# A change to a kernel

A Trainium2 kernel in raw Bass. Each change is traced through the code before it is run; then its result is given, and at the end why.

## The inputs

From the reference program:

~~~python
D_MODEL = 1024
BATCH = 1
SEQ = 256
DEPTH = 1
SB_HEADS = 8
SB_HEAD_DIM = 64
SB_WIDTH = SB_HEADS * SB_HEAD_DIM
SB_BLOCK = 128
POOL_WINDOWS = (2, 4, 8, 16)
POOL_GROUPS = 4
POOL_GROUP_DIM = 64
POOL_WIDTH = POOL_GROUPS * POOL_GROUP_DIM
GM_GROUPS = 4
GM_GROUP_DIM = 64
GM_WIDTH = GM_GROUPS * GM_GROUP_DIM
GM_CHUNK = 128
N_BRANCH = 3
D_FF = 4 * D_MODEL
RMS_EPS = 1e-6
IN_SIZES = (SB_WIDTH, SB_WIDTH, SB_WIDTH, POOL_WIDTH, GM_WIDTH, GM_WIDTH, N_BRANCH * D_MODEL)
D_IN = sum(IN_SIZES)
IN_SPLITS = tuple(int(s) for s in np.cumsum(IN_SIZES)[:-1])
DEPTH_2 = 2
N_MIXERS = 2
N_CONV_LAYERS = (DEPTH_2 + 1) // 2
N_ATTN_LAYERS = DEPTH_2 // 2
N_HEADS = 16
HEAD_DIM = D_MODEL // N_HEADS
MOBA_BLOCK = 256
MOBA_TOP_K = 3
Q_CHUNK = 64
CONV_WIDTH = 31
D_FF_2 = 4 * D_MODEL
N_MOD = 6
EPS = 1e-6
_drawn_inputs = setup_inputs
def setup_inputs(seed=0):
    out = dict(first_inputs(seed))
    for name, value in second_inputs(seed + 1).items():
        if name != "x":
            out[name + "_2"] = value
    return out
def setup_inputs(seed=0):
    import zlib
    import numpy as np
    out = dict(_drawn_inputs(seed))
    spreads = {}
    factors = {'gm_gain': 4.664,
     'b_spatial': 3.01,
     'mix_norm_g_2': 3.805,
     'conv_b_in_2': 8.0,
     'conv_dw_b_2': 8.0,
     'conv_ln_g_2': 4.692,
     'conv_ln_b_2': 8.0,
     'conv_b_out_2': 8.0,
     'attn_q_norm_g_2': 8.0,
     'attn_k_norm_g_2': 8.0}
    for name, (base, spread) in spreads.items():
        noise = np.random.default_rng([zlib.crc32(name.encode()), seed]).standard_normal(out[name].shape)
        drawn = base * np.exp(spread * noise) if base else spread * noise
        out[name] = __import__('jax').numpy.asarray(drawn.astype(out[name].dtype))
    for name, factor in factors.items():
        out[name] = (out[name] * factor).astype(out[name].dtype)
    return out
~~~

## The kernel

This version passes the check below. Parts that the changes do not touch are left out, as marked.

~~~python
from contextlib import ExitStack
import numpy as np
import concourse.bass as bass
from concourse import mybir
ALU = mybir.AluOpType
ACT = mybir.ActivationFunctionType
AX = mybir.AxisListType
F32 = mybir.dt.float32
F32R = mybir.dt.float32r
I32 = mybir.dt.int32
P = 128
SEQ = 256
TT = SEQ // P
D = 1024
KT = D // P
# ... lines 16 to 31 left out
U_MLP = (29, 73, 121)
# ... lines 33 to 71 left out
def build_kernel(nc, x, w_in, w_pool, pool_scale, gm_gain, w_spatial, b_spatial, w_br_sb, w_br_pool,
# ... lines 73 to 78 left out
    with ctx:
# ... lines 80 to 97 left out
        hTh = place("hTh", [P, KT, SEQ], F32R)
        hTl = place("hTl", [P, KT, SEQ], F32R)
# ... lines 100 to 102 left out
        modT = place("modT", [P, 96])
# ... lines 104 to 110 left out
        big = area("big", 33600)
# ... lines 112 to 114 left out
        ada_raw = ada_area("ada_raw", 0, [P, 2, 4, 512])
        ada_acc = acc_area("ada_acc", 0, [P, 512])
        pool_mean = acc_area("pool_mean", 0, [P, 2, SEQ])
        row_a = row_area("row_a", 0, [P, D])
        row_b = row_area("row_b", 4096, [P, D])
# ... lines 120 to 122 left out
        row_s = big("row_s", 11264, [P, SEQ])
        y_tmp = big("y_tmp", 12288, [P, D])
# ... lines 125 to 130 stand in the diff
        gate = big("gate", 0, [P, 6, TT, 512])
        qT = big("qT", 24576, [P, 4, SEQ])
# ... lines 133 to 154 left out
        csg = row_area("csg", 4096, [P, 2, 2, SEQ])
# ... lines 156 to 158 left out
        mid_acc = [hid_area("mid_acc0", 8192, [P, 512]), ada_acc]
# ... lines 160 to 166 left out
        ps = ctx.enter_context(nc.psum_tensor("ps", [P, 8, 512], F32))
        ident = cst[:, C_ID:C_ID + P]
        ones = cst[:, C_ONE:C_ONE + P]
        tri = cst[:, C_TRI:C_TRI + P]
        m01 = cst[:, C_M01:C_M01 + P]
        keep = cst[:, C_KEEP:C_KEEP + P]
# ... lines 173 to 178 left out
        def sem(name):
            return ctx.enter_context(nc.semaphore(name))
# ... lines 181 to 186 left out
        ada_step = sem("ada_step")
        ada_cols = sem("ada_cols")
        ada_kept = sem("ada_kept")
# ... lines 190 to 210 left out
        mod_ok = sem("mod_ok")
        x_ver = sem("x_ver")
# ... lines 213 to 221 left out
        rstd_row = sem("rstd_row")
        whole_made = sem("whole_made")
# ... lines 224 to 227 left out
        first_relu = sem("first_relu")
# ... lines 229 to 236 stand in the diff
        gelu_done = sem("gelu_done")
# ... lines 238 to 276 left out
        cs_ln = sem("cs_ln")
# ... lines 278 to 323 left out
        def unit_w(pe, u, j, act_h, act_l, k0, bank, first, nk=4):
            slot = slot_of(u, j)
            pe.wait_ge(lo_made, u + 1)
            wh = hi[:, slot].rearrange("p (k n) -> p k n", k=nk)
            wl = lo[:, slot].rearrange("p (k n) -> p k n", k=nk)
            for k4 in range(0, nk, 4):
                for ct in range(UNIT // nk // P):
                    o = ps[:, bank + ct // 2, (ct % 2) * SEQ:(ct % 2 + 1) * SEQ]
                    c = slice(ct * P, (ct + 1) * P)
                    for k in range(k4, k4 + 4):
                        mm(pe, o, wh[:, k, c], act_h[:, k0 + k], first and k == 0 and ct % 2 == 0)
                        mm(pe, o, wh[:, k, c], act_l[:, k0 + k])
                        last = mm(pe, o, wl[:, k, c], act_h[:, k0 + k])
            last.then_inc(used, 1)
        def unit_w_by_k(pe, units, k0, banks, fill, nk=4):
            tiles = UNIT // nk // P
            for u in units:
                if fill:
                    pe.wait_ge(lo_made, u + 1)
            def products(w, act, k, u, bank, start=False):
                wk = w[:, slot_of(u, None)].rearrange("p (k n) -> p k n", k=nk)[:, k]
                for ct in range(tiles):
                    o = ps[:, bank + ct // 2, (ct % 2) * SEQ:(ct % 2 + 1) * SEQ]
                    last = mm(pe, o, wk[:, ct * P:(ct + 1) * P], act[:, k0 + k], start and ct % 2 == 0)
                return last
            for k in range(nk):
                if not fill:
                    first_lo_pe(pe, k0 + k)
                pe.wait_ge(hT_hi, 8 * fill + k0 + k + 1)
                for u, bank in zip(units, banks):
                    products(hi, hTh, k, u, bank, k0 == 0 and k == 0)
                    products(lo, hTh, k, u, bank)
                pe.wait_ge(hT_lo, 8 * fill + k0 + k + 1)
                for u, bank in zip(units, banks):
                    last = products(hi, hTl, k, u, bank)
                    if k == nk - 1:
                        last.then_inc(used, 1)
# ... lines 361 to 378 left out
        def unit_x(pe, u, j, act_h, act_l, k0, outs, first, nk=4, cols=512, final=False, need=None, tail=None):
# ... lines 380 to 419 left out
        def branch_tile(pe, c, tt):
# ... lines 421 to 425 left out
            for k in range(4):
                mm(pe, o, hidh[:, k, t], wh[:, k], k == 0)
# ... lines 428 to 436 stand in the diff
        def x_transposes(pe, norm, ks, tt):
# ... lines 438 to 448 left out
        def merged_act(act, fill, c):
            for k in range(4 * c, 4 * c + 4):
                act.wait_ge(tr_done, 4 * fill + k // 2 + 1)
                nc.scalar.activation(hTh[:, k], tr_bank(k), ACT.Identity, bias=0.0,
                                     scale=1.0).then_inc(hT_hi, 1)
# ... lines 454 to 476 left out
        def hT_act(act, norm, bias=None):
# ... lines 478 to 493 left out
        def hT_dve(dve, norm, b, scale, bias=None):
# ... lines 495 to 553 left out
        def ss_col(post, c, tt=0, n=1):
            at = 4 * post + 2 * c + tt
            return stat[:, at:at + n]
        def rstd_col(post, tt=0, n=1):
            at = 8 + 2 * post + tt
            return stat[:, at:at + n]
        def first_col(post, tt, n=1):
            at = 32 + 2 * post + tt
            return stat[:, at:at + n]
        PART_SS = stat[:, 36:37]
# ... lines 564 to 570 left out
        def first_sum_dve(dve, post, tt):
            nc.vector.tensor_scalar(first_col(post, tt), ss_col(post, 0, tt), EPS, None,
                                    ALU.add).then_inc(first_sums, 1)
# ... lines 574 to 580 left out
        def newton_dve(dve, root, post, tt):
            y, at = rstd_col(post, tt), 16 + 2 * post + tt
            a = stat[:, at:at + 1]
            dve.wait_ge(guess_ok, root + tt + 1)
# ... lines 585 to 591 stand in the diff
            root = NORM_ROOT[norm]
            if norm == 0:
                act.wait_ge(x_in[0], 16)
            if norm <= 2:
                for tt in range(TT):
                    for c in range(2 - tt):
                        if norm:
                            act.wait_ge((x_half, x_ver)[c], 2 * (norm - 1) + tt + 1)
                        elif tt:
                            act.wait_ge(x_in[1], 16)
                        square_x(tt, c)
                    if tt == (norm > 0):
                        act.wait_ge(ss_act, SS_BEFORE[norm] + 2)
                        root_act(act, root, 0, 0)
            else:
                nc.scalar.preload_act_table_set(LN_EXP)
                act_step(act, free - 2)
                act.wait_ge(x_half, 2 * norm)
                square_x(0, 0)
                square_x(1, 0)
                act.wait_ge(x_ver, 2 * norm - 1)
                square_x(0, 1)
                act.wait_ge(ss_act, SS_BEFORE[norm] + 3)
                root_act(act, root, 0, 0)
                act.wait_ge(x_part, norm - 2)
                nc.scalar.activation(junk_act[:, 1, 1, 0:SEQ], X[:, 1, 512:768], ACT.Square,
                                     scale=D ** -0.5, accum_out=PART_SS).then_inc(ss_act, 1)
            act.wait_ge(last_square, norm + 1)
# ... lines 620 to 631 stand in the diff
            if norm <= 2:
                if norm:
                    dve.wait_ge(x_ver, 2 * norm)
                for tt in range(TT):
                    dve.wait_ge(ss_act, SS_BEFORE[norm] + (1, 3)[tt])
                    first_sum_dve(dve, 0, tt)
                    if tt == 0:
                        square_last(dve, 512)
            else:
                dve.wait_ge(ss_act, SS_BEFORE[norm] + 4)
                dve.wait_ge(first_sums, root + 1)
                nc.vector.scalar_tensor_tensor(out=first_col(0, 1), in0=ss_col(0, 0, 1), scalar=EPS,
                                               in1=PART_SS, op0=ALU.add, op1=ALU.add).then_inc(first_sums, 1)
                dve.wait_ge(x_ver, 2 * norm)
                square_last(dve, SEQ)
            y, v, a = rstd_col(0, 0, TT), stat[:, 24:26], stat[:, 16:18]
# ... lines 648 to 653 stand in the diff
            dve.wait_ge(guess_ok, root + 2)
            link(dve, nc.vector.tensor_tensor(a, y, y, ALU.mult))
            link(dve, nc.vector.scalar_tensor_tensor(out=a, in0=a, scalar=-0.5, in1=v, op0=ALU.mult,
                                                     op1=ALU.mult))
            nc.vector.scalar_tensor_tensor(out=y, in0=a, scalar=1.5, in1=y, op0=ALU.add,
                                           op1=ALU.mult).then_inc(rstd_ok, 1)
        def dve_inc(s, n=1):
            nc.vector.sem_inc(s, n)
        def stay_warm(n, bank=7, by=None):
            for _ in range(n):
                nc.tensor.matmul(ps[:, bank, 0:P], ident if by is None else by, ident if by is None else by,
                                 start=True, stop=True)
        def norm_pe(pe, norm, between=None):
            early, late = range(KT // 2), range(KT // 2, KT)
            if norm == 0:
                for tt in range(TT):
                    pe.wait_ge(x_in[tt], 16)
                    x_transposes(pe, norm, range(KT), tt)
                between()
# ... lines 673 to 681 stand in the diff
                    pe.wait_ge(x_ver, 2 * (norm - 1) + tt + 1)
                    x_transposes(pe, norm, late, tt)
# ... lines 684 to 690 stand in the diff
                            ada_sum(pe, ADA_HEAD[1][0], bank=7)
# ... lines 692 to 696 left out
        def y_bank(tt, c, base=0):
# ... lines 698 to 744 left out
        def gated_dve(dve, which, last, row, scale=None, base=0, between=lambda: None):
            for tt, c in QUARTERS[:3]:
# ... lines 747 to 749 left out
                nc.vector.tensor_tensor(x, x, y, ALU.add).then_inc((x_half, x_ver)[c], 1)
            if scale is not None:
                dve.wait_ge(ss_act, SS_BEFORE[which + 1] + 1)
                first_sum_dve(dve, 0, 0)
            dve.wait_ge(tile1_half, which - 1)
            y, x = y_half(1, 1), halves(X, 1)[1]
            link(dve, nc.vector.tensor_tensor(y, y_bank(1, 1, base), row[:, 512:D], ALU.mult))
            nc.vector.tensor_tensor(x, x, y, ALU.add).then_inc(x_part, 1)
            dve.wait_ge(used, last + 1)
            y, x = y[:, 0:SEQ], X[:, 1, 768:D]
            dve.wait_ge(x_part, which - 1)
            link(dve, nc.vector.tensor_tensor(y, ps[:, TAIL_BANK[which], 0:SEQ], row[:, 768:D], ALU.mult))
# ... lines 762 to 785 stand in the diff
                nc.tensor.matmul(ps[:, b, 0:2], zero_r[:], zero_r[:, 0:2], start=True, stop=False,
# ... lines 787 to 791 left out
            def second(par_, u, j, chunk, after=(None, None), final=False):
                pe.wait_ge(hid_lo, chunk)
                for h in range(2):
                    unit_x(pe, u + h, j + h, hid(hidh, par_), hid(hidl, par_), 0,
                           lambda tt, c, h=h: y_bank(tt, h), False, final=final and h == 1,
# ... lines 797 to 825 stand in the diff
                nc.scalar.activation(relu[:], ps[:, bank:bank + 2].rearrange("p b n -> p (b n)"),
                                     ACT.Relu).then_inc(done, 1)
            def hi_of(par_, chunk):
                act.wait_ge(sq_done, chunk + 1)
                nc.scalar.activation(hid(hidh, par_).rearrange("p k n -> p (k n)"), sqr[:],
                                     ACT.Copy).then_inc(hid_hi, 1)
            act_step(act, u0)
            act.wait_ge(used, u0 + 2)
# ... lines 834 to 836 left out
            def body(u, s, js, chunk):
                for j in js:
                    if j % 4 == 1 and j < len(js) - 1:
                        act.wait_ge(used, u + (j + 1))
                        relu_of(4, relu_done)
                    act_step(act, u + j, j=s + j)
                    if j % 4 == 1 and j < len(js) - 1:
                        hi_of(1 - j // 4, chunk + j // 4)
# ... lines 845 to 852 stand in the diff
                if free:
                    pool.wait_ge(hid_lo, chunk)
                nc.gpsimd.tensor_tensor(sqr[:], relu[:], relu[:], ALU.mult).then_inc(sq_done, 1)
            square(8 * m, m > 0, (first_relu, m + 1))
# ... lines 857 to 869 stand in the diff
        def mid_load(pool, q, h):
            at = 2 * q + h
            _, layer, c = ADA_MID[q]
            pool.wait_ge(ada_step, STEPS_BEFORE_MID + 4 * at - (0 if at else 4))
            src = rows3(ada_w_2[layer])[:, 4 * h:4 * h + 4, c * 512:c * 512 + 512]
            pool.dma_start(ada_raw[:, 0], src).then_inc(mid_landed, 16)
        def ada_load(sp, chunk, h):
            number, layer, c = chunk
            sp.wait_ge(ada_step, number * 8 + (4 * h + 4))
            src = rows3(ada_w_2[layer])[:, 4 * h:4 * h + 4, bass.ds(c * 512, 512)]
            sp.dma_start(ada_raw[:, h], src).then_inc(ada_landed[h], 16)
# ... lines 881 to 906 stand in the diff
            for h in range(2):
# ... lines 908 to 914 stand in the diff
            u0 = U_MLP[m]
            def lo_of(par_, chunk):
                dve.wait_ge(hid_hi, chunk + 1)
# ... lines 918 to 920 left out
# ... lines 921 to 940 stand in the diff
                if j == 3:
                    ada_unit(dve, ADA_LAST[m][0], 1, skip(m))
                dve_step(dve, u0 + 26 + j)
# ... lines 944 to 954 stand in the diff
            def first(n, j, c, h):
                load(sp, n, v1[:, 4 * h:4 * h + 4, bass.ds(c * 512, 512)], j)
            def second(n, j, c, h):
                load(sp, n, v2[:, bass.ds(c * 4, 4), h * 512:h * 512 + 512], j)
# ... lines 959 to 961 left out
            if m == 1:
                sp.wait_ge(ada_step, 8 + 8 * MID_PAST)
            for h in range(2):
                ada_load(sp, ADA_HEAD[m], h)
            for h in range(2):
# ... lines 967 to 979 stand in the diff
        ada_bT = par("ada_b", 0, 96)
        qsq = big("qsq", 24576, [P, TT, 512])
# ... lines 982 to 987 left out
        def mod_shift(layer, vec, k):
            return modT[:, (layer * 6 + vec) * 8 + k:(layer * 6 + vec) * 8 + k + 1]
        def mod_scale(layer, vec, k):
            return mod_shift(layer, vec + 1, k)
# ... lines 992 to 1001 left out
        def conv_lo(dve, k):
            dve.wait_ge(cs_y, k + 1)
# ... lines 1004 to 1009 stand in the diff
            return ps[:, bank:bank + 2]
# ... lines 1011 to 1014 left out
        def row(v, n=D):
            return v.partition_broadcast(P)
# ... lines 1017 to 1131 left out
        def _(pe):
# ... lines 1133 to 1258 left out
            def square_by_rows(first, b):
                for h in range(2):
                    for c in range(2):
                        unit_x(pe, first + 2 * h + c, None, hTh, hTl, 4 * h,
                               lambda tt, _, c=c: y_bank(tt, c), h == 0, need=8 * b if c == 0 else None,
# ... lines 1264 to 1273 left out
            def conv_in(c):
                if c >= 2:
# ... lines 1276 to 1285 stand in the diff
                    pe.wait_ge(sel_made, 2 * c + kk + 1)
# ... lines 1287 to 1291 left out
            def moments(c):
# ... lines 1293 to 1295 left out
                for k in (2 * c, 2 * c + 1):
                    pe.wait_ge(cs_sq, k + 1)
                    last = mm(pe, ps[:, 4, SEQ:2 * SEQ], ones, cxc[:, k])
# ... lines 1299 to 1308 stand in the diff
            pe.wait_ge(conv_kept, 2)
# ... lines 1310 to 1312 left out
            conv(1)
# ... lines 1314 to 1326 stand in the diff
            norm_pe(pe, 4)
            def qkv(c, between=lambda: None):
                if 2 <= c < 4:
                    pe.wait_ge(qk_kept, c - 1)
                for h in range(2):
                    if c == 0:
                        unit_x_by_k(pe, U_QKV + h, 4 * h, lambda tt: ps[:, tt], 6)
                        continue
                    unit_x(pe, U_QKV + 2 * c + h, None, hTh, hTl, 4 * h,
                           lambda tt, _: ps[:, QKV_BANK[c] + tt], h == 0)
                    if h == 0:
                        between()
# ... lines 1339 to 1351 left out
            def qk_transposes(src, which):
                pe.wait_ge(qk_n, which + 1)
                for f in range(4):
                    for k in (2 * f, 2 * f + 1):
                        for tt in range(TT):
                            at = (k % 2) * SEQ + tt * P
# ... lines 1358 to 1371 stand in the diff
            pe.wait_ge(qk_kept, 4)
# ... lines 1373 to 1435 left out
        def _(act):
# ... lines 1437 to 1519 left out
            norm_act(act, 1, U_OUT + 4)
# ... lines 1521 to 1528 stand in the diff
                act_step(act, U_CIN + 2 * c)
                act.wait_ge(used, U_CIN + 2 * c + 2)
# ... lines 1531 to 1541 stand in the diff
                        nc.scalar.activation(cacc[:, k], ps[:, 4, k * SEQ:(k + 1) * SEQ], ACT.Identity,
                                             bias=par("conv_dw_b", k)).then_inc(conv_kept, 1)
            nc.scalar.preload_act_table_set(LN_EXP)
            act.wait_ge(first_sum, 1)
            nc.scalar.activation(cmean[:], ps[:, 4, 0:SEQ], ACT.Copy, scale=1.0 / SEQ).then_inc(first_mean, 1)
# ... lines 1547 to 1551 left out
            nc.scalar.activation(ctmp[:], ps[:, 4, 0:SEQ], ACT.Square, scale=1.0 / D).then_inc(shift_ok, 1)
            nc.scalar.activation(cshift[:], ps[:, 4, 0:SEQ], ACT.Copy, scale=1.0 / D).then_inc(shift_ok, 1)
            act.wait_ge(var_ok, 2)
            link_act(act, nc.scalar.activation(crstd[:], cvar[:], ACT.Ln))
            nc.scalar.activation(crstd[:], crstd[:], ACT.Exp, scale=-0.5).then_inc(ln_guess, 1)
            nc.scalar.preload_act_table_set(SILUS)
            for k in range(KT + 1):
                if k < KT:
                    act.wait_ge(cs_ln, k + 1)
                    nc.scalar.activation(cxc[:, k], cxc[:, k], ACT.Silu,
                                         bias=par("conv_ln_b", k)).then_inc(cs_y, 1)
                if k:
                    act.wait_ge(cs_y, k)
                    nc.scalar.activation(hTh[:, k - 1], cxc[:, k - 1], ACT.Copy).then_inc(hT_hi, 1)
            for u in range(U_COUT, U_COUT + 2):
                act_step(act, u)
# ... lines 1568 to 1576 stand in the diff
                nc.scalar.activation(qsq[:], pair(QKV_BANK[c]), ACT.Square).then_inc(qk_sq, 1)
                copy_qkv(c)
            def copy_qkv(c):
                dst = (Qs, Ks, Vs)[c // 2]
                nc.scalar.activation(dst[:, :, (c % 2) * 512:(c % 2 + 1) * 512], pair(QKV_BANK[c]),
                                     ACT.Copy).then_inc(qk_kept, 1)
            def keep_T(dst, which):
                for f in range(4):
                    act.wait_ge(qk_tr, 4 * which + f + 1)
                    nc.scalar.activation(dst[:, 2 * f:2 * f + 2].rearrange("p k n -> p (k n)"),
                                         ps[:, QK_BANK[which][f]], ACT.Copy,
                                         scale=qk_gain[:, which:which + 1]).then_inc(qk_T, 1)
            def pair_exps(k):
                act.wait_ge(s_max, k + 1)
                for j, (i, c) in enumerate(softmax_rows):
                    a = aS[:, k % 4, i, c]
# ... lines 1593 to 1599 stand in the diff
            act_step(act, U_QKV + 8)
# ... lines 1601 to 1630 left out
        def _(dve):
# ... lines 1632 to 1775 left out
            def mod_scales(layer, vec):
                sc = (layer * 6 + vec + 1) * 8
                g = par("mix_g" if vec == 0 else "mlp_g", 8 * layer, 8)
                link(dve, nc.vector.scalar_tensor_tensor(out=modT[:, sc:sc + 8], in0=modT[:, sc:sc + 8],
                                                         scalar=1.0, in1=g, op0=ALU.add, op1=ALU.mult))
                dve_inc(mod_ok)
# ... lines 1782 to 1790 stand in the diff
            link(dve, nc.vector.memset(u_pad[:, :, :, PAD + SEQ:], 0.0))
            def glu(c):
                if c >= 2:
                    dve.wait_ge(*taps_in(c - 2))
                for i in range(2):
# ... lines 1796 to 1802 stand in the diff
                dve_step(dve, U_CIN + 2 * c)
# ... lines 1804 to 1810 left out
            for k in range(KT):
                if k < 2:
                    nc.vector.tensor_tensor(cacc[:, k], cacc[:, k], cmean[:], ALU.subtract).then_inc(cs_xc, 1)
                else:
                    dve.wait_ge(conv_pe, 2 * (k // 2) + 2)
                    nc.vector.scalar_tensor_tensor(
                        out=cacc[:, k], in0=ps[:, 4 + k // 2, (k % 2) * SEQ:(k % 2 + 1) * SEQ],
                        scalar=par("conv_dw_b", k), in1=cmean[:], op0=ALU.add,
# ... lines 1819 to 1826 stand in the diff
# ... lines 1827 to 1839 left out
            for k in range(KT + 2):
                if k < KT:
# ... lines 1842 to 1844 left out
                    dve.wait_ge(cs_xc, KT + k + 1)
                    nc.vector.scalar_tensor_tensor(out=cxc[:, k], in0=cacc[:, k],
                                                   scalar=par("conv_ln_g", k), in1=crstd[:],
# ... lines 1848 to 1865 stand in the diff
# ... lines 1866 to 1868 left out
                nc.vector.tensor_reduce(stat[:, 64 + 16 * c:80 + 16 * c].rearrange("p (t h) -> p t h", t=TT),
                                        qsq[:].rearrange("p t (h d) -> p t h d", d=HD), AX.X,
                                        ALU.add).then_inc(qk_ss, 1)
# ... lines 1872 to 1921 left out
# ... lines 1922 to 1932 stand in the diff
# ... lines 1933 to 1939 left out
            pool.wait_ge(ada_kept, 2 + 1)
# ... lines 1941 to 1951 left out
            pool.wait_ge(o_lo, 8)
# ... lines 1953 to 1958 stand in the diff
            pool.wait_ge(ada_step, STEPS_BEFORE_MID)
# ... lines 1960 to 1972 left out
# ... lines 1973 to 1986 stand in the diff
                    a = aS[:, k % 4, :, c]
                    y = s_col(k, 12 + 2 * j, 2).unsqueeze(2).broadcast_to([P, 2, c.stop - c.start])
# ... lines 1989 to 2011 left out
~~~

## The check

Each version is built for the chip and then run in the instruction-level simulator with its race detector on. The run must end, and the outputs must be finite and agree with the reference within bounds. A version can fail by a data race, a semaphore race, a deadlock, NaN or inf, wrong values, a read of memory that it has not written, or a refusal by the build. The simulator fills memory that was never written with NaN and refuses most reads of bytes that still belong to an earlier tile.

## Change 1, to the kernel above

~~~diff
--- before.py
+++ after.py
@@ -125,6 +125,7 @@
         relu = big("relu", 16384, [P, 4 * SEQ])
         sqr = big("sqr", 20480, [P, 4 * SEQ])
         whole = big("whole", 24576, [P, KT, SEQ])
+        ada_four = big("ada_four", 24576, [P, 4 * 512])
         prow = big("prow", 16384, [P, 2, P])
         dwrow = big("dwrow", 24576, [P, 2, P])
         wsrow = big("wsrow", 18432, [P, 4, P])
@@ -229,8 +230,7 @@
         sq_done = sem("sq_done")
         hid_hi = sem("hid_hi")
         hid_lo = sem("hid_lo")
-        row_bc = sem("row_bc")
-        row_kept = sem("row_kept")
+        bias_in = sem("bias_in")
         qkv_kept = sem("qkv_kept")
         kT_kept = sem("kT_kept")
         p_kept = sem("p_kept")
@@ -428,9 +428,9 @@
                 mm(pe, o, hidl[:, k, t], wh[:, k])
                 last = mm(pe, o, hidh[:, k, t], wl[:, k])
             last.then_inc(sb_tile if tt == 0 else used, 1)
-        NORM_BANKS = ((4, 5, 6, 7), (4, 5, 0, 1), (4, 5, 6, 7), (4, 5, 0, 1), (4, 6, 7, 2), (0, 1, 2, 4))
-        ROW_BANK = (3, 3, 3, 3, 3, 5)
-        WARM_BANK = (2, 6, 2, 2, 5, 3)
+        NORM_BANKS = ((4, 5, 6, 7), (4, 5, 0, 1), (4, 5, 0, 1), (4, 5, 0, 1), (4, 6, 7, 2), (0, 1, 2, 4))
+        ROW_BANK = (3, 3, 6, 3, 3, 5)
+        WARM_BANK = (2, 6, 6, 2, 5, 3)
         TAIL_BANK = (None, None, 6, 5, 3, 5)
         def tr_bank(k, banks=(4, 5, 6, 7)):
             return ps[:, banks[k // 2], (k % 2) * SEQ:(k % 2 + 1) * SEQ]
@@ -585,7 +585,7 @@
             link(dve, nc.vector.scalar_tensor_tensor(out=a, in0=y, scalar=half_col(post, tt), in1=y, op0=ALU.mult,
                                                      op1=ALU.mult))
             link(dve, nc.vector.scalar_tensor_tensor(out=y, in0=a, scalar=1.5, in1=y, op0=ALU.add, op1=ALU.mult))
-        def norm_act(act, norm, free, bias=None):
+        def norm_act(act, norm, free, bias=None, scales=0):
             def square_x(tt, c):
                 nc.scalar.activation(junk_act[:, tt, c], halves(X, tt)[c], ACT.Square,
                                      scale=D ** -0.5, accum_out=ss_col(0, c, tt)).then_inc(ss_act, 1)
@@ -620,12 +620,14 @@
             root_act(act, root, 0, 1)
             if free:
                 act_step(act, free - 1)
+            if scales:
+                act.wait_ge(mod_ok, scales)
             hT_act(act, norm, bias)
         def square_last(dve, n):
             x = X[:, 1, D - n:D]
             nc.vector.scalar_tensor_tensor(out=junk_dve[:, 0:n], in0=x, scalar=1.0 / D, in1=x, op0=ALU.mult,
                                            op1=ALU.mult, accum_out=ss_col(0, 1, 1)).then_inc(last_square, 1)
-        def norm_dve(dve, norm, scale=None, between=lambda: None):
+        def norm_dve(dve, norm, scale=None, between=lambda: None, scales=lambda: None):
             root = NORM_ROOT[norm]
             if norm == 0:
                 dve.wait_ge(x_in[1], 16)
@@ -648,6 +650,7 @@
             dve.wait_ge(last_square, norm + 1)
             dve.wait_ge(first_sums, root + 2)
             link(dve, nc.vector.tensor_tensor(v, ss_col(0, 1, 0, TT), first_col(0, 0, TT), ALU.add))
+            scales()
             if norm:
                 first_scaled(dve, norm, scale)
             between()
@@ -673,9 +676,11 @@
             elif norm <= 2:
                 if norm == 1:
                     ada_sum(pe, ADA_HEAD[0][0], bank=7)
-                stay_warm((2, 6)[norm - 1], bank=(6, 4)[norm - 1])
+                    stay_warm(2, bank=6)
+                else:
+                    four_sums(pe)
                 for tt in range(TT):
-                    if tt:
+                    if tt and norm == 1:
                         stay_warm(5, bank=WARM_BANK[norm])
                     pe.wait_ge(x_half, 2 * (norm - 1) + tt + 1)
                     x_transposes(pe, norm, early, tt)
@@ -684,7 +689,7 @@
                 stay_warm(6, bank=WARM_BANK[norm])
             else:
                 if norm == 4:
-                    pe.wait_ge(row_kept, 2)
+                    pe.wait_ge(ada_kept, event(ADA_LAST[1][0]) + 2)
                 for ks, done in ((early, x_half), (late, x_ver)):
                     for tt in range(TT):
                         if norm == 3 and done is x_ver and tt:
@@ -762,24 +767,36 @@
             nc.vector.tensor_tensor(x, x, y, ALU.add).then_inc(x_ver, 1)
             if scale is not None:
                 norm_dve(dve, which + 1, scale, between)
-        def gate_row(pe, layer, i):
-            pe.wait_ge(ada_kept, (11, 21, 22, 24)[2 * layer + i] + 1)
-            for k in range(KT):
-                m = layer * 48 + (2, 5)[i] * 8 + k
-                last = nc.tensor.matmul(ps[:, 6 + k // 4, (k % 4) * P:(k % 4 + 1) * P],
-                                        modT[:, m:m + 1].broadcast_to([P, P]), ident,
+        def event(number):
+            if not isinstance(number, int):
+                return number + -3
+            return number - (0, 4, 3)[(number > 2) + (number > 10)]
+        FOUR = 7
+        def gate_row(pe, number):
+            pe.wait_ge(ada_step, number * 8 + 16)
+            pe.wait_ge(ada_kept, event(number) + 1)
+            nc.tensor.matmul(ps[:, 7], ones, ada_acc[:], start=True, stop=True).then_inc(ada_cols, 1)
+        def keep_row(dve, number, biases, row, half):
+            dve.wait_ge(ada_cols, event(number) + 1)
+            dve.wait_ge(bias_in, 16 * biases)
+            r = row[:, 512 * half:512 * half + 512]
+            nc.vector.tensor_tensor(r, ps[:, 7], r, ALU.add).then_inc(ada_kept, 1)
+        def four_sums(pe):
+            pe.wait_ge(ada_kept, FOUR + 1)
+            for q in range(16):
+                last = nc.tensor.matmul(ps[:, 7, q:q + 1], ada_four[:, q * P:(q + 1) * P], ones[:, 0:1],
                                         start=True, stop=True)
-            last.then_inc(row_bc, 1)
-        def keep_row(act, layer, i):
-            act.wait_ge(row_bc, 2 * layer + i + 1)
-            nc.scalar.activation((row_a, row_b)[i][:], pair(6).rearrange("p b n -> p (b n)"),
-                                 ACT.Copy).then_inc(row_kept, 1)
+            last.then_inc(ada_cols, 1)
+        def keep_four(dve):
+            dve.wait_ge(ada_cols, FOUR + 1)
+            nc.vector.tensor_tensor(modT[:, 0:16], ps[:, 7, 0:16], ada_bT[:, 0:16], ALU.add).then_inc(ada_kept, 1)
+            dve.wait_ge(ada_kept, FOUR + 2)
         def hid(t, c):
             return t[:, 4 * (c % 2):4 * (c % 2) + 4]
         def mlp_pe(pe, m):
             u0 = U_MLP[m]
             if m < 2:
-                pe.wait_ge(ada_kept, ADA_HEAD[m][0] + 2)
+                pe.wait_ge(ada_kept, event(ADA_HEAD[m][0]) + 2)
             for h in range(2):
                 unit_w_by_k(pe, [u0 + h], 4 * h, [6], (2, 5, 8)[m])
             for b in range(4):
@@ -797,29 +814,27 @@
                            tail=TAIL_BANK[2 * m + 1] if final and h == 1 else None)
                     if after[h] is not None:
                         after[h]()
-            def two_chunks(i, numbers):
+            def two_chunks(i, sums):
                 n, s = 8 * i + (u0 + 2), u0 + 2
                 first(n, s, 2 * i + (7 * m + 1))
                 second(0, n + 2, s + 2, 2 * i + (8 * m + 1))
-                if numbers:
-                    ada_sum(pe, numbers[0])
+                if sums:
+                    sums[0]()
                 first(n + 4, s + 4, 2 * i + (7 * m + 2))
                 second(1, n + 6, s + 6, 2 * i + (8 * m + 2))
-                if len(numbers) > 1:
-                    ada_sum(pe, numbers[1])
-            with nc.tensor.Fori(0, 3 if m < 2 else 2, 1) as i:
-                two_chunks(i, [chunk[0] for chunk in ada_loop(m, i)] if m < 2 else [])
-            if m == 2:
-                two_chunks(2, [ADA_HEAD[m][0]])
-            n = u0 + 26
+                if len(sums) > 1:
+                    sums[1]()
+            def columns(number):
+                return lambda: ada_sum(pe, number)
+            def gate(number):
+                return lambda: gate_row(pe, number)
+            with nc.tensor.Fori(0, 2, 1) as i:
+                two_chunks(i, [columns(chunk[0]) for chunk in ada_loop(m, i)] if m == 1 else [])
+            two_chunks(2, [gate(chunk[0]) for chunk in ada_loop(m, 2)] if m < 2 else [gate(ADA_HEAD[m][0])])
+            n, of = u0 + 26, (columns, gate, gate)[m]
             first(n, n, 7 * m + 7)
-            second(0, n + 2, n + 2, 8 * m + 7,
-                   (lambda: ada_sum(pe, ADA_TAIL[m][0]), (lambda: gate_row(pe, m - 1, 1)) if m else None))
-            def last_sum():
-                if m:
-                    pe.wait_ge(row_kept, 2)
-                ada_sum(pe, ADA_LAST[m][0])
-            second(1, n + 4, n + 4, 8 * m + 8, (last_sum if m < 2 else None, None), final=True)
+            second(0, n + 2, n + 2, 8 * m + 7, (of(ADA_TAIL[m][0]), None))
+            second(1, n + 4, n + 4, 8 * m + 8, (of(ADA_LAST[m][0]) if m < 2 else None, None), final=True)
         def mlp_act(act, m):
             u0 = U_MLP[m]
             def relu_of(bank, done):
@@ -845,8 +860,6 @@
             with nc.scalar.Fori(0, 3, 1) as i:
                 body(8 * i + (u0 + 2), u0 + 2, range(8), 2 * i + (8 * m + 1))
             body(u0 + 26, u0 + 26, range(4) if m < 2 else range(3), 8 * m + 7)
-            if m:
-                keep_row(act, m - 1, 1)
         def mlp_pool(pool, m):
             def square(chunk, free, done):
                 pool.wait_ge(*done)
@@ -857,13 +870,15 @@
             with nc.gpsimd.Fori(1, 8, 1) as c:
                 square(c + 8 * m, True, (relu_done, c + (7 * m + 1)))
         ADA_IN = [(0, 0, 6), (1, 0, 7)]
-        ADA_MID = [(11, 0, 11), (12, 1, 6)]
-        ADA_HEAD = ((2, 0, 8), (13, 1, 7), (22, 1, 10))
-        ADA_TAIL = ((9, 0, 9), (20, 1, 8), (23, 1, 11))
-        ADA_LAST = ((10, 0, 10), (21, 1, 9))
+        ADA_MID = [(11, 1, 7), (12, 1, 8)]
+        ADA_HEAD = ((2, 0, 8), (13, 1, 9), (22, 1, 10))
+        ADA_TAIL = ((9, 0, 9), (20, 1, 4), (23, 1, 11))
+        ADA_LAST = ((10, 1, 6), (21, 1, 5))
         MID_FIRST, MID_PAST = ADA_MID[0][0], ADA_MID[0][0] + len(ADA_MID)
         STEPS_BEFORE_MID = 8 + 8 * MID_FIRST
         def ada_loop(m, i):
+            if m == 1 and isinstance(i, int):
+                return [(18, 0, 10), (19, 0, 11)]
             return [(2 * i + (11 * m + 3 + q), m, 2 * i + q) for q in range(2)]
         def skip(m):
             return len(ADA_MID) if m else 0
@@ -881,26 +896,26 @@
         def ada_sum(pe, number, acc=None, bank=6):
             acc = ada_acc if acc is None else acc
             pe.wait_ge(ada_step, number * 8 + 16)
-            pe.wait_ge(ada_kept, number + 1)
+            pe.wait_ge(ada_kept, event(number) + 1)
             for q in range(4):
                 last = nc.tensor.matmul(ps[:, bank, q:q + 1], acc[:, q * P:(q + 1) * P],
                                         ones[:, 0:1], start=True, stop=True)
             last.then_inc(ada_cols, 1)
-        def ada_unit(dve, number, h, skipped=0):
+        def ada_unit(dve, number, h, skipped=0, acc=None):
             dve.wait_ge(ada_landed[h], (number - skipped) * 16 + 16)
-            ada_half(dve, number, h, ada_raw[:, h], ada_acc)
+            ada_half(dve, number, h, ada_raw[:, h], ada_acc[:] if acc is None else acc)
         def mid_unit(dve, q, h):
             dve.wait_ge(mid_landed, 16 * (2 * q + h + 1))
-            ada_half(dve, ADA_MID[q][0], h, ada_raw[:, 0], mid_acc[q])
+            ada_half(dve, ADA_MID[q][0], h, ada_raw[:, 0], mid_acc[q][:])
         def ada_half(dve, number, h, rows, acc):
             for k in range(4):
                 step = number * 8 + (8 + 4 * h + k)
                 w, s = rows[:, k], cond[:, 4 * h + k:4 * h + k + 1]
                 if h == 0 and k == 0:
-                    ins = nc.vector.tensor_scalar(acc[:], w, s, None, ALU.mult)
+                    ins = nc.vector.tensor_scalar(acc, w, s, None, ALU.mult)
                 else:
                     dve.wait_ge(ada_step, step)
-                    ins = nc.vector.scalar_tensor_tensor(out=acc[:], in0=w, scalar=s, in1=acc[:],
+                    ins = nc.vector.scalar_tensor_tensor(out=acc, in0=w, scalar=s, in1=acc,
                                                          op0=ALU.mult, op1=ALU.add)
                 ins.then_inc(ada_step, 1)
         def late_steps(dve, last):
@@ -908,7 +923,7 @@
                 dve_step(dve, last - 1 + h)
         def ada_keep(dve, chunk, bank=6):
             number, layer, c = chunk
-            dve.wait_ge(ada_cols, number + 1)
+            dve.wait_ge(ada_cols, event(number) + 1)
             at = bass.ds(c * 4 + 48 * layer, 4)
             nc.vector.tensor_tensor(modT[:, at], ps[:, bank, 0:4], ada_bT[:, at], ALU.add).then_inc(ada_kept, 1)
         def mlp_dve(dve, m):
@@ -921,20 +936,27 @@
             dve_step(dve, u0)
             dve_step(dve, u0 + 1)
             lo_of(0, 8 * m)
-            def body(u, s, js, chunk, ada):
+            def body(u, s, js, chunk, ada, keep=None, acc=lambda c: None):
                 for j in js:
                     if j // 4 < len(ada) and j % 2 == 0:
-                        ada_unit(dve, ada[j // 4][0], j // 2 % 2, skip(m))
+                        number, _, c = ada[j // 4]
+                        ada_unit(dve, number, j // 2 % 2, skip(m), acc(c))
                     dve_step(dve, u + j, j=s + j)
                     if j % 4 == 1:
                         lo_of(1 - j // 4, chunk + j // 4)
-                    if j // 4 < len(ada) and j % 4 == 3:
-                        ada_keep(dve, ada[j // 4])
-            with nc.vector.Fori(0, 3 if m < 2 else 2, 1) as i:
-                body(8 * i + (u0 + 2), u0 + 2, range(8), 2 * i + (8 * m + 1),
-                     ada_loop(m, i) if m < 2 else [])
-            if m == 2:
-                body(16 + (u0 + 2), u0 + 2, range(8), 4 + (8 * m + 1), [ADA_HEAD[m]])
+                    if keep is not None and j // 4 < len(ada) and j % 4 == 3:
+                        keep(ada[j // 4])
+            def keep_gate(chunk):
+                number, layer, c = chunk
+                keep_row(dve, number, BIASES[m, c], (row_a, row_b)[c > 5], c % 2)
+            def columns(chunk):
+                ada_keep(dve, chunk)
+            with nc.vector.Fori(0, 2, 1) as i:
+                body(8 * i + (u0 + 2), u0 + 2, range(8), 2 * i + (8 * m + 1), ada_loop(m, i) if m < 2 else [],
+                     columns if m else None, (lambda c: None) if m else (lambda c: ada_four[:, bass.ds(c * 512, 512)]))
+            body(16 + (u0 + 2), u0 + 2, range(8), 4 + (8 * m + 1), ada_loop(m, 2) if m < 2 else [ADA_HEAD[m]],
+                 keep_gate)
+            keep_late = keep_gate if m else columns
             for j in range(4 if m < 2 else 3):
                 if j < 2:
                     ada_unit(dve, ADA_TAIL[m][0], j, skip(m))
@@ -944,11 +966,14 @@
                 if j == 1:
                     lo_of(1, 8 * m + 7)
                 if j == 2:
-                    ada_keep(dve, ADA_TAIL[m])
+                    keep_late(ADA_TAIL[m])
                     if m < 2:
                         ada_unit(dve, ADA_LAST[m][0], 0, skip(m))
             if m < 2:
-                ada_keep(dve, ADA_LAST[m])
+                keep_late(ADA_LAST[m])
+        BIASES = {(0, 4): 1, (0, 5): 1, (1, 10): 2, (1, 11): 2, (1, 4): 3, (1, 5): 3, (2, 10): 4, (2, 11): 4}
+        def bias_row(pool, row_, layer, vec):
+            pool.dma_start(row_[:], row(ada_b_2[layer, vec * D:vec * D + D])).then_inc(bias_in, 16)
         def mlp_sp(sp, m, w1, w2, ada_free):
             u0 = U_MLP[m]
             v1, v2 = rows3(w1), rows3(w2)
@@ -967,13 +992,16 @@
                 first(u0 + 2 + h, u0 + 2 + h, 1, h)
             for h in range(2):
                 second(u0 + 4 + h, u0 + 4 + h, 0, h)
-            with nc.sync.Fori(0, 3, 1) as i:
+            def two_chunks(i):
                 n, s = 8 * i + (u0 + 6), u0 + 6
                 for j in range(8):
                     c = 2 * i + (2, 1, 3, 2)[j // 2]
                     (first, second)[j // 2 % 2](n + j, s + j, c, j % 2)
                     if m < 2 and j % 2 == 0:
                         ada_load(sp, ada_loop(m, i)[j // 4], j // 2 % 2)
+            with nc.sync.Fori(0, 2, 1) as i:
+                two_chunks(i)
+            two_chunks(2)
             for h in range(2):
                 second(u0 + 30 + h, u0 + 30 + h, 7, h)
                 ada_load(sp, ADA_TAIL[m], h)
@@ -1004,6 +1032,8 @@
             dve.wait_ge(hT_hi, 32 + k + 1)
             nc.vector.tensor_tensor(hTl[:, k], cxc[:, k], hTh[:, k].bitcast(F32),
                                     ALU.subtract).then_inc(hT_lo, 1)
+        def cin_bank(c):
+            return 2 - 2 * (c % 2)
         def chunk_bank(g):
             return 2 * (g % 2)
         def pair(bank):
@@ -1276,10 +1306,10 @@
                     pe.wait_ge(u_ok, 2 * (c - 1))
                 units = [U_CIN + 2 * c + h for h in range(2)]
                 if c == 0:
-                    unit_w_by_k(pe, units, 0, [chunk_bank(c), chunk_bank(c) + 1], 3, nk=8)
+                    unit_w_by_k(pe, units, 0, [cin_bank(c), cin_bank(c) + 1], 3, nk=8)
                     return
                 for h in range(2):
-                    unit_w(pe, units[h], None, hTh, hTl, 0, chunk_bank(c) + h, True, nk=8)
+                    unit_w(pe, units[h], None, hTh, hTl, 0, cin_bank(c) + h, True, nk=8)
             def conv(c):
                 pe.wait_ge(*taps_in(c))
                 for kk in range(2):
@@ -1299,10 +1329,8 @@
                 return last
             norm_pe(pe, 2)
             conv_in(0)
-            gate_row(pe, 0, 0)
             conv_in(1)
             conv_in(2)
-            pe.wait_ge(row_kept, 1)
             ada_sum(pe, ADA_MID[0][0], mid_acc[0], 7)
             conv(0)
             conv_in(3)
@@ -1314,13 +1342,13 @@
             pe.wait_ge(first_mean, 1)
             moments(0)
             conv(2)
-            ada_sum(pe, ADA_MID[1][0], mid_acc[1], 7)
             moments(1)
-            pe.wait_ge(ada_kept, MID_FIRST + 2 + 1)
+            pe.wait_ge(ada_kept, event(ADA_MID[0][0]) + 2)
             conv(3)
             moments(2)
             moments(3).then_inc(cs_sum, 1)
-            stay_warm(30)
+            ada_sum(pe, ADA_MID[1][0], mid_acc[1], 7)
+            stay_warm(26, bank=2)
             square_by_rows(U_COUT, 4)
             norm_pe(pe, 3)
             mlp_pe(pe, 1)
@@ -1358,14 +1386,11 @@
                             last = nc.tensor.transpose(ps[:, QK_BANK[which][f], at:at + P],
                                                        src[:, tt, k * P:(k + 1) * P], ident)
                     last.then_inc(qk_tr, 1)
-            def first_unit_done():
-                gate_row(pe, 1, 0)
             def q_transposes():
                 pe.wait_ge(qk_kept, 3)
                 qk_transposes(Qs, 0)
             qkv(0)
-            qkv(1, first_unit_done)
-            pe.wait_ge(row_kept, 3)
+            qkv(1)
             qkv(2)
             qkv(3)
             qkv(4, q_transposes)
@@ -1521,8 +1546,7 @@
             mlp_act(act, 0)
             post_act(act, 1, U_MLP[0] + 31)
             def mod_norm(norm, free, layer, vec):
-                act.wait_ge(mod_ok, norm - 1)
-                norm_act(act, norm, free, lambda k: mod_shift(layer, vec, k))
+                norm_act(act, norm, free, lambda k: mod_shift(layer, vec, k), norm - 1)
             mod_norm(2, U_CIN, 0, 0)
             nc.scalar.preload_act_table_set(SIGMOIDS)
             for c in range(4):
@@ -1531,11 +1555,9 @@
                 for i in range(2):
                     if c >= 2:
                         act.wait_ge(u_ok, 2 * (c - 2) + i + 1)
-                    nc.scalar.activation(csg[:, c % 2, i], ps[:, chunk_bank(c) + 1, i * SEQ:(i + 1) * SEQ],
+                    nc.scalar.activation(csg[:, c % 2, i], ps[:, cin_bank(c) + 1, i * SEQ:(i + 1) * SEQ],
                                          ACT.Sigmoid, bias=par("conv_b_in", 8 + 2 * c + i)).then_inc(glu_sig, 1)
                 act_step(act, U_CIN + 2 * c + 1)
-                if c == 0:
-                    keep_row(act, 0, 0)
                 if c == 2:
                     act.wait_ge(conv_pe, 2)
                     for k in range(2):
@@ -1568,9 +1590,8 @@
             mod_norm(3, U_COUT + 4, 0, 3)
             mlp_act(act, 1)
             mod_norm(4, U_QKV, 1, 0)
-            def keep_qkv(c, between=lambda: None):
+            def keep_qkv(c):
                 act_step(act, U_QKV + 2 * c)
-                between()
                 act_step(act, U_QKV + 2 * c + 1)
                 if c:
                     act.wait_ge(qk_ss, c)
@@ -1593,7 +1614,7 @@
                     nc.scalar.activation(a, a, ACT.Exp, scale=SCALE, bias=s_col(k, 4 + j, 1),
                                          accum_out=s_col(k, 8 + j, 1)).then_inc(s_exp, 1)
             keep_qkv(0)
-            keep_qkv(1, lambda: keep_row(act, 1, 0))
+            keep_qkv(1)
             keep_qkv(2)
             keep_qkv(3)
             act.wait_ge(qk_gain_in, 64)
@@ -1782,9 +1803,11 @@
             def mod_hT(norm, b, layer, vec, last):
                 hT_dve(dve, norm, b, lambda k: mod_scale(layer, vec, k), lambda k: mod_shift(layer, vec, k))
                 late_steps(dve, last)
-            mod_scales(0, 0)
+            def first_scales():
+                keep_four(dve)
+                mod_scales(0, 0)
             post_dve(dve, 1, U_MLP[0] + 31, row_b)
-            norm_dve(dve, 2, lambda k: mod_scale(0, 0, k))
+            norm_dve(dve, 2, lambda k: mod_scale(0, 0, k), scales=first_scales)
             mod_hT(2, 3, 0, 0, U_MLP[0] + 31)
             dve.wait_ge(tr_done, 16)
             link(dve, nc.vector.memset(u_pad[:, :, :, 0:PAD], 0.0))
@@ -1796,7 +1819,7 @@
                     dve.wait_ge(glu_sig, 2 * c + i + 1)
                     nc.vector.scalar_tensor_tensor(
                         out=u_pad[:, c % 2, i, PAD:PAD + SEQ],
-                        in0=ps[:, chunk_bank(c), i * SEQ:(i + 1) * SEQ],
+                        in0=ps[:, cin_bank(c), i * SEQ:(i + 1) * SEQ],
                         scalar=par("conv_b_in", 2 * c + i), in1=csg[:, c % 2, i], op0=ALU.add,
                         op1=ALU.mult).then_inc(u_ok, 1)
             for c in range(CHUNKS):
@@ -1819,8 +1842,6 @@
                         op1=ALU.subtract).then_inc(cs_xc, 1)
                 if k == 1:
                     mid_unit(dve, 1, 1)
-                if k == 3:
-                    ada_keep(dve, ADA_MID[1], 7)
             dve.wait_ge(cs_sum, 1)
             nc.vector.tensor_scalar(cvar[:], ps[:, 4, SEQ:2 * SEQ], 1.0 / D, EPS, ALU.mult,
                                     ALU.add).then_inc(var_ok, 1)
@@ -1848,18 +1869,19 @@
                                                    op0=ALU.mult, op1=ALU.mult).then_inc(cs_ln, 1)
                 if k >= 2:
                     conv_lo(dve, k - 2)
+            ada_keep(dve, ADA_MID[1], 7)
             for h in range(2):
                 ada_unit(dve, ADA_HEAD[1][0], h, skip(1))
                 dve_step(dve, U_COUT + h, turn=h == 0)
             dve.wait_ge(pool_x, 1)
-            dve.wait_ge(row_kept, 1)
+            dve.wait_ge(ada_kept, event(8) + 2)
             mod_scales(0, 3)
             gated_dve(dve, 2, U_COUT + 3, row_a, lambda k: mod_scale(0, 3, k),
                       between=lambda: ada_keep(dve, ADA_HEAD[1], 7))
             mod_hT(3, 5, 0, 3, U_COUT + 3)
             mlp_dve(dve, 1)
             mod_scales(1, 0)
-            dve.wait_ge(row_kept, 2)
+            dve.wait_ge(ada_kept, event(19) + 2)
             gated_dve(dve, 3, U_MLP[1] + 31, row_b, lambda k: mod_scale(1, 0, k))
             mod_hT(4, 6, 1, 0, U_MLP[1] + 31)
             for c in range(4):
@@ -1922,11 +1944,11 @@
             for u in range(U_WO, U_WO + 2):
                 dve_step(dve, u, turn=u == U_WO)
             mod_scales(1, 3)
-            dve.wait_ge(row_kept, 3)
+            dve.wait_ge(ada_kept, event(21) + 2)
             gated_dve(dve, 4, U_WO + 3, row_a, lambda k: mod_scale(1, 3, k), base=4)
             mod_hT(5, 8, 1, 3, U_WO + 3)
             mlp_dve(dve, 2)
-            dve.wait_ge(row_kept, 4)
+            dve.wait_ge(ada_kept, event(23) + 2)
             gated_dve(dve, 5, U_MLP[2] + 31, row_b)
         @block.gpsimd
         def _(pool):
@@ -1953,6 +1975,8 @@
             pool.dma_start(row_a[:], row(g_mix_post[0])).then_inc(row_a_in, 16)
             pool.dma_start(row_b[:], row(g_ff_post[0])).then_inc(row_b_in, 16)
             pool.dma_start(row_c[:], row(conv_b_out_2[0])).then_inc(row_c_in, 16)
+            pool.wait_ge(x_ver, 2)
+            bias_row(pool, row_a, 0, 2)
             mlp_pool(pool, 0)
             pool.wait_ge(dw_ok, 1)
             mid_load(pool, 0, 0)
@@ -1973,14 +1997,20 @@
             mid_load(pool, 1, 1)
             for k in range(4, KT):
                 stationaries(k)
-            pool.wait_ge(row_kept, 1)
+            pool.wait_ge(ada_kept, event(8) + 2)
             pool.wait_ge(row_c_in, 16)
             pool.wait_ge(tr_done, 16)
             link_pool(pool, nc.gpsimd.tensor_tensor(row_c[:], row_c[:], row_a[:], ALU.mult))
             for tt in range(TT):
                 link_pool(pool, nc.gpsimd.tensor_tensor(X[:, tt], X[:, tt], row_c[:], ALU.add))
             nc.gpsimd.sem_inc(pool_x, 1)
+            pool.wait_ge(cs_ln, KT)
+            bias_row(pool, row_b, 0, 5)
+            pool.wait_ge(x_ver, 6)
+            bias_row(pool, row_a, 1, 2)
             mlp_pool(pool, 1)
+            pool.wait_ge(x_ver, 8)
+            bias_row(pool, row_b, 1, 5)
             for k in range(PAIRS):
                 pool.wait_ge(s_recip, k + 1)
                 for j, c in enumerate(query_tiles):
~~~

### Trace

1. Hunks in order.
- New `ada_four` at big+24576, 4*512*4 = 8192 bytes, the same bytes as `whole`. `row_bc`/`row_kept` go and `bias_in` comes.
- `NORM_BANKS[2]` becomes (4,5,0,1), `ROW_BANK[2]` 6, `WARM_BANK[2]` 6.
- `norm_act` waits on `mod_ok` later. `norm_dve` gains `scales()`.
- `norm_pe` runs `four_sums` for norm 2, and norm 4 waits on `ada_kept`.
- `event`, `four_sums` and `keep_four` are new, and `gate_row` and `keep_row` are rewritten.
- The MLP loops of PE, DVE and SP become two dynamic trips plus one static trip. The ada chunk tables are permuted.
- `bias_row` DMAs from Pool fill `row_a`/`row_b`. `cin_bank` gives conv-in banks 2,0,2,0.
- The second mid sum moves behind `moments(3)`, and the warm-up moves to bank 2.

2. Chunk coverage. Layer 0: 0–3 in numbers 3–6, 4–5 in 7–8, 6–7 in 0–1, 8 in 2, 9 in 9, 10–11 in 18–19. Layer 1: 0–3 in 14–17, 4–5 in 20–21, 6 in 10, 7–9 in 11–13, 10–11 in 22–23. All 24 appear once.

3. Event counts. `event` maps 0,1,2 to themselves, 7,8,9,10 to 3,4,5,6, and `FOUR` is 7. Then 11 gives 8, 13 gives 10, 18 gives 15, 21 gives 18, 23 gives 20. In the dynamic loop of m=1, number 14+2i+q minus 3 gives 11..14. A sum waits for `event+1`, a keep leaves `event+2`. `four_sums` waits for 8, the value after number 10; `keep_four` waits `ada_cols` 8 and leaves 9; number 11 waits for 9. The chain has no gap.

4. Is there a cycle through `four_sums`? DVE keeps number 10 at the end of `mlp_dve(0)`, before the post-norm. PE runs `four_sums` before the transposes of norm 2. DVE reaches `keep_four` after the statistics, and ACT waits for `mod_ok` 1 only before `hT_act`. Nothing loops back.

5. `ada_four` contents. Trips i=0,1 write c=0..3 at c*512, ending at 2048. The sixteen columns go to `modT[:, 0:16]`, which are layer 0 vec 0 and 1. Number 7 then starts `ada_acc`, last read by the sum of number 2, which its keep waited for. `whole`, `qT` and `dwrow` share these bytes. Their use, and the placement of the conv buffers, are in omitted lines and stay undecided.

6. Gate rows. `ones.T @ ada_acc` is a column sum on every partition, 512 fp32, exactly one bank. Bank 7 was written by `unit_w_by_k(... [6] ...)` for the first chunk (2048/4/128 = 4 tiles, banks 6 and 7). Its relu precedes `hid_lo`, which `second(0)` waits for, so bank 7 is free by `two_chunks(2)`. Norm 4 transposes into bank 7 only after `ada_kept` 20, when number 21 is kept. DVE reads one PSUM input and one SBUF input, which is legal.

7. Norm 2 banks. Late transposes of tile 0 go to banks 0 and 1 after `x_ver` 3, when the post-norm update has consumed y of tile 0. Warm-up in bank 6 follows the `ada_kept` 8 wait, so number 10's columns there have been read. The row matmul itself is in omitted lines. Conv-in chunk 0 writes banks 2 and 3, released by `x_ver` 4. Chunk 1 writes banks 0 and 1 after `conv_in(0)` waited for all eight `hT_hi` and `hT_lo`. Chunks 2 and 3 wait for `u_ok` 2 and 4, which release banks 2 and 0.

8. Does the later mid sum destroy conv chunk 3 in bank 7? `moments(3)` waits for `cs_sq` 8, which depends on DVE's reads of bank 7 for k=6,7. The sum follows it. It waits for `ada_kept` 10, the first mid keep. DVE keeps number 12 before number 13 rewrites `ada_acc`. The warm-up moved to bank 2, so it leaves those columns alone.

9. `modT` reads by DVE. `mod_scales(0,0)` follows `wait_ge(ada_kept, FOUR + 2)`. The wait before `mod_scales(0,3)` is only 6, but DVE already waited for 9. Chunks 14–17 come before `mod_scales(1,0)`; PE's gate for 18 waits for `ada_kept` 16 and DVE waits for its `ada_cols`.

10. Row buffers. Bias 1 enters `row_a` after `x_ver` 2, once post 0 has read it. Bias 2 enters `row_b` after `cs_ln` 8; `csg` (row area 4096..8192) was last read by glu, long before. Bias 3 enters `row_a` after `x_ver` 6, bias 4 enters `row_b` after `x_ver` 8. These loads are ordered after the printed earlier users. Attention-time users of the row area may be in omitted lines.

11. Do increments of `bias_in` stay apart? All four DMAs use `.then_inc(bias_in, 16)` and `keep_row` waits for `16 * biases`.
- DMA 1: number 7 waits for 16 in MLP 0, well before DMA 2 is issued.
- DMA 2: issued after `pool.wait_ge(cs_ln, KT)`. DMA 3: issued after `pool.wait_ge(x_ver, 6)`. Between them Pool has no wait on `bias_in`. The only wait for 32 is in `keep_row` of numbers 18 and 19, in the static trip of MLP 1, after `x_ver` 6. Norm and conv-out progress proves nothing about DMA 2 having landed.
- DMA 4: `x_ver` 8 follows `keep_row` of 20 and 21, which waited for 48, so it is ordered.

12. Consequence. DMA 2 and DMA 3 may both be in flight when DVE waits for 32. Starting at 16, sixteen increments of DMA 3, or a mixture, can meet that wait while `row_b` still lacks its bias. The Trainium skill's DMA page says two DMAs on one queue are not ordered in completion, and that two in flight on one semaphore can pass a wait early. Real timing leaves a long interval, so values would likely be right, but no edge exists. The kernel otherwise gives its back-to-back row loads `row_a_in`, `row_b_in`, `row_c_in`, and paces `mid_landed` by `ada_step`.

13. Weighing. Counts, banks and chunk tables close. The open edge is the wait `bias_in >= 32`, which increments of the second or the third bias DMA can meet. The same gap leaves DVE's read of `row_b` unordered with DMA 2, but the ambiguous wait is the cause. Overlaps in omitted lines come second. The forecast is a semaphore race, less than certain because the detector may count same-queue Pool DMAs as ordered.

Verdict before the run: it fails with a semaphore race (chance of passing: 42 in 100).

### Result

The version failed with a data race.

~~~text
PsumBankConflict: PSUM bank conflict (core 0): DVE READ(ps) and the earlier PE WRITE(ps) both use PSUM bank 6, partitions 0-31, and nothing orders them: the earlier instruction is PE instruction #2245 and engine DVE is only synchronized with PE instructions through #2240.
Prior Instruction I-3040 :  PE Matmult out=[dt.float32@ps_set+3072:[[4096, 128], [1, 128]]] in=[dt.float32@cst_55_set:[[1184, 128], [1, 128]], dt.float32@cst_55_set:[[1184, 128], [1, 128]]] start_tensor_calc=True stop_tensor_calc=True tile_size=(128, 128) tile_position=(0, 0) 
Current Instruction I-8574 : DVE TensorTensor wait:S[rstd_row]>=3 out=[dt.float32@whole_76_set:[[2048, 128], [1, 256]]] in=[dt.float32@whole_76_set:[[2048, 128], [1, 256]], dt.float32@ps_set+3072:[[4096, 128], [1, 256]]] op=AluOpType.mult  update:S[whole_made]++1
~~~

## Trying a fix

DVE's `TensorTensor` I-8574, after `rstd_row` >= 3, reads columns 0-255 at `ps+3072`. 3072 / 512 is bank 6, the new `ROW_BANK[2]`. PE's I-3040 is a 128-column `stay_warm` matmul of `ident` there: the change also set `WARM_BANK[2]` to 6. DVE knows PE only through #2240; the warm-up write is #2245. Queue order on PE does not order it against DVE; likely the left-out end of `norm_pe` warms up after the row.

The warm-up needs a bank without a concurrent reader. Row bank 3 must stay given up, since conv-in chunk 0 now writes it; bank 7 holds the columns `keep_four` reads. Bank 2 is free after `x_ver` 4. No other norm's pair coincides.

Separately, step 11's `bias_in` gap is closed on Pool.

~~~diff
--- before.py
+++ after.py
@@ -431,5 +431,5 @@
         NORM_BANKS = ((4, 5, 6, 7), (4, 5, 0, 1), (4, 5, 0, 1), (4, 5, 0, 1), (4, 6, 7, 2), (0, 1, 2, 4))
         ROW_BANK = (3, 3, 6, 3, 3, 5)
-        WARM_BANK = (2, 6, 6, 2, 5, 3)
+        WARM_BANK = (2, 6, 2, 2, 5, 3)
         TAIL_BANK = (None, None, 6, 5, 3, 5)
         def tr_bank(k, banks=(4, 5, 6, 7)):
@@ -2008,4 +2008,5 @@
             bias_row(pool, row_b, 0, 5)
             pool.wait_ge(x_ver, 6)
+            pool.wait_ge(bias_in, 32)
             bias_row(pool, row_a, 1, 2)
             mlp_pool(pool, 1)
~~~

Warm-up returns to bank 2, which the passing version used for norm 2; conv-in chunk 0 overwrites it later on the same engine with a starting matmul. Row bank 6 then keeps its values until DVE has read them. The Pool wait puts the third bias DMA after the first two, whose 32 increments need nothing that follows, so no cycle arises. Left-out readers of bank 2 and faults later than norm 2 remain the risk. Chance of passing: 66 in 100.

The patched version passed the check.

The run confirms bank 2 for norm 2's warm-ups; the patch was not run on a chip. It cures the bank conflict without added order there. The Pool wait, not tested alone, supplies the edge that step 11 found missing, but holds the third bias load and Pool's MLP 1 work until the second load has landed. That warm-ups follow the row, and that bank 2 is free after `x_ver` 4, are readings of left-out lines.

## Why change 1 failed

By the Trainium skill's PSUM page, two engines on one bank and quadrant at once raise `PSUM_COLLISION` and can return wrong data; queue order on PE holds back no reader on DVE. Before the change, index 2 held row bank 3 and warm-up bank 2. A chip could meet that error, and a warm-up that runs after the row matmul and before DVE's read also overwrites the row's first 128 columns with the identity's product. The chip outcome is not run.

The trace in hindsight. Step 7 went wrong. It says "Warm-up in bank 6 follows the `ada_kept` 8 wait, so number 10's columns there have been read", then sets the row matmul aside as omitted. That sentence holds, but the step checked bank 6 only against earlier contents, although step 1 had listed both `ROW_BANK[2]` and `WARM_BANK[2]` as 6. Comparing the two printed tables index by index would have shown that only index 2 matches. Step 13's claim that the banks close is false for the same reason, and its forecast of a semaphore race named the wrong fault.

The gap in steps 11 and 12 rests on a real rule: an increment that a wait did not count, but that can fill the count in place of one counted, races when it is ordered neither after that wait nor after the increments counted. Whether the check would have objected without the patch's Pool wait is not run.

To carry over. When a change moves result and dummy-matmul banks in parallel tables, compare the tables index by index, and check each dummy write against readers on other engines that are still pending, besides what the bank held before.
